# A change to a kernel

A Trainium2 kernel in raw Bass. Each change is traced through the code before it is run; then its result is given, and at the end why.

## The inputs

From the reference program:

~~~python
D_MODEL = 1024
BATCH = 1
SEQ = 512
DEPTH = 2
PLE_DIM = 256
HEAD_DIM = 64
SB_WIDTH = D_MODEL // 4
SB_HEADS = SB_WIDTH // HEAD_DIM
MLA_WIDTH = D_MODEL // 2
MLA_HEADS = MLA_WIDTH // HEAD_DIM
MLA_NOPE_DIM = 64
MLA_ROPE_DIM = 32
MLA_V_DIM = HEAD_DIM
MLA_Q_RANK = 384
MLA_KV_RANK = 256
CONV_WIDTH = D_MODEL // 4
CONV_K = 3
MIX_WIDTH = SB_WIDTH + MLA_WIDTH + CONV_WIDTH
IN_SIZES = (SB_WIDTH, SB_WIDTH, SB_WIDTH,
            MLA_Q_RANK, MLA_KV_RANK, MLA_ROPE_DIM,
            CONV_WIDTH, CONV_WIDTH, CONV_WIDTH)
IN_WIDTH = sum(IN_SIZES)
D_FF = 2816
Q_BLOCK = 128
ROPE_BASE = 10000.0
EPS = 1e-6
NEG_INF = -1e30
N_HEADS_A = 12
N_KV_A = 4
IDX_HEADS = 8
IDX_DIM = 64
IDX_ROPE_DIM = 32
TOPK_MAX = 256
DIL_PATTERNS = ((128, 1), (512, 4), (2048, 16))
HEADS_PER_DIL = 4
N_MEM_HEADS = 4
MEM_TOKENS = 256
D_FF_2 = ((8 * D_MODEL // 3 + 255) // 256) * 256
BLK = 128
ROPE_THETA = 10000.0
NEG = -1e30
A_IN = sum(A_SIZES)
B_IN = sum(B_SIZES)
def setup_inputs(seed=0):
    out = dict(first_inputs(seed))
    for name, value in second_inputs(seed + 1).items():
        if name != "x":
            out[name + "_2"] = value
    return out
def setup_inputs(seed=0):
    import zlib
    import numpy as np
    out = dict(_drawn_inputs(seed))
    spreads = {}
    factors = {'g_mla_q': 6.565,
     'g_mla_kv': 4.512,
     'g_ple_pre': 3.488,
     'l0_norm_mix_2': 7.922,
     'l0_norm_mem_2': 8.0,
     'l0_norm_ffn_2': 7.766,
     'l1_norm_mix_2': 8.0,
     'l1_norm_mem_2': 22.373,
     'l1_norm_ffn_2': 21.551}
    for name, (base, spread) in spreads.items():
        noise = np.random.default_rng([zlib.crc32(name.encode()), seed]).standard_normal(out[name].shape)
        drawn = base * np.exp(spread * noise) if base else spread * noise
        out[name] = __import__('jax').numpy.asarray(drawn.astype(out[name].dtype))
    for name, factor in factors.items():
        out[name] = (out[name] * factor).astype(out[name].dtype)
    return out
~~~

## The kernel

This version passes the check below. Parts that the changes do not touch are left out, as marked.

~~~python
from contextlib import ExitStack, contextmanager
import numpy as np
import concourse.bass as bass
from concourse import mybir
P = 128
D, S, DEPTH = 1024, 512, 2
KD = D // P
QB = S // P
PLE = 256
HD = 64
FF = 2816
KF = FF // P
# ... lines 13 to 64 left out
    def full(self, s, k=1):
        self.items[s.name] = self.items.get(s.name, 0) + k
        return self._value(s) + self.credit.get(s.name, 0)
# ... lines 68 to 86 left out
def program(nc, A, trips):
    ctx = ExitStack()
    at = [-(-nc.sbuf_base // 32) * 32]
# ... lines 90 to 123 left out
    stat = sb("stat", [P, 8, 4])
# ... lines 125 to 128 left out
    raw = [sb(f"raw{j}", [P, TILES * P], offset=o) for j, o in enumerate(slot_at)]
    WL = [sb(f"WL{j}", [P, TILES * P], F32R, offset=o) for j, o in enumerate(slot_at)]
    WH = [sb(f"WH{j}", [P, TILES * P], F32R, offset=o + 4 * KB) for j, o in enumerate(slot_at)]
# ... lines 132 to 146 left out
    VMEM = {"dsa": sb("VMEMa", [P, MB, 4 * HD], offset=ar + 80 * KB), "dil": sb("VMEMb", [P, MB, 4 * HD], offset=ar + 48 * KB)}
    exch = sb("exch", [P, NE], offset=ar + 44 * KB)
    ST = sb("ST", [P, 2, 2, 4 * QB], offset=ar + 44 * KB + 1088)
    XT = sb("XT", [P, 2, 2, 4 * QB], offset=ar + 44 * KB + 1344)
    XD = sb("XD", [P, 2, 2, 4 * QB], offset=ar + 44 * KB + 1600)
    XM = sb("XM", [P, 2, QB, 2 * 4 * QB], offset=ar + 44 * KB + 1856)
    XN = sb("XN", [P, 2, 4 * QB], offset=ar + 44 * KB + 2880)
    XF = sb("XF", [P, 2, 4 * QB], offset=ar + 44 * KB + 3008)
    OH = {"dsa": sb("OHa", [P, KD, S], F32R, offset=ar + 56 * KB), "dil": sb("OHb", [P, KD // 2, S], F32R, offset=ar + 56 * KB), "mla": HH}
    OL = {"dsa": sb("OLa", [P, KD, S], F32R, offset=ar + 16 * KB), "dil": sb("OLb", [P, KD // 2, S], F32R, offset=ar + 64 * KB), "mla": HL}
    OH["mem_dil"], OL["mem_dil"] = OH["dil"], OL["dil"]
    PH = sb("PH", [P, 2, S], F32R, offset=HHo + 12 * KB)
    PL = sb("PL", [P, 2, S], F32R, offset=HLo + 12 * KB)
    PRAW = sb("PRAW", [P, 2, S], offset=HLo + 8 * KB)
    NRAW = sb("NRAW", [P, KD, MEM], offset=Yo)
    PR = sb("PR", [P, 8 * S], offset=Yo)
    PR2 = sb("PR2", [P, 8 * S], offset=HLo)
    PRM = sb("PRM", [P, 8 * MEM], offset=SQo)
    PRT = {"mla": sb("PRTa", [P, 4 * S], offset=SQo)}
    PRT["dsa"] = PRT["dil"] = PRT["mem_dil"] = sb("PRTb", [P, 8 * S], offset=HHo)
    SBE = [sb("SBE0", [P, 2, S], offset=SQo), sb("SBE1", [P, 2, S], offset=ar + 52 * KB)]
    SBL = sb("SBL", [P, 2, 10 * P], offset=Yo)
    SBW = sb("SBW", [P, 2, 10 * P], offset=HHo + 4 * KB)
    POSI = sb("POSI", [P, S], I32, offset=HLo)
    POSF = sb("POSF", [P, S], offset=HLo + 2 * KB)
    ARG = sb("ARG", [P, 2, S], offset=HLo + 4 * KB)
    newF = sb("newF", [P, 2, S], offset=HHo)
    newI = sb("newI", [P, 2, S], offset=HHo + 4 * KB)
    PA, PB, PC, PD = (ctx.enter_context(nc.psum_tensor(f"ps{x}", [P, 2, S], F32)) for x in "ABCD")
    MS_Y, MS_X = PD[:, 0], PD[:, 1]
    credit = {}
    def sem(name, start=0):
        credit[name] = start
        return ctx.enter_context(nc.semaphore(name))
    landed = [sem(f"w_landed{j}") for j in range(RING + 2)]
    w_hi = sem("w_hi")
    w_split = sem("w_split")
    piece_used = sem("piece_used", AHEAD)
    x_in = [sem(f"x_in{k}") for k in range(4)]
    vec_in, cf_in, consts_in = sem("vec_in"), sem("cf_in"), sem("consts_in")
    consts_ok = sem("consts_ok")
    vec_ok = sem("vec_ok")
    dve_step = sem("dve_step")
    act_step = sem("act_step")
    x_ready, x_held = sem("x_ready"), sem("x_held")
    hh_ready, hl_ready = sem("hh_ready"), sem("hl_ready")
    sq_ready, sq_used = sem("sq_ready"), sem("sq_used", 2)
    xs_ready, xsum_ready = sem("xs_ready"), sem("xsum_ready")
    xms_ready = sem("xms_ready")
    rs_ready, ry_ready = sem("rs_ready"), sem("ry_ready")
    ysq_ready, yss_step, out_free = sem("ysq_ready"), sem("yss_step"), sem("out_free", 2)
    ms_ready = sem("ms_ready")
    gs_ready, sg_ready, hf_ready, hidh_ready, hid_ready = map(sem, ("gs_ready", "sg_ready", "hf_ready", "hidh_ready", "hid_ready"))
    gu_free = sem("gu_free")
    yb_ready = sem("yb_ready")
    pj_done = sem("pj_done", 2)
    vt_ready, vt_done = sem("vt_ready"), sem("vt_done", 2)
    z_ready, zl_ready, zsp_ready, e_ready, w_ready = map(sem, ("z_ready", "zl_ready", "zsp_ready", "e_ready", "w_ready"))
    sbo_ready = sem("sbo_ready")
    cv_ready = sem("cv_ready")
    oh_ready, ol_ready = sem("oh_ready"), sem("ol_ready")
    ch_ready, cl_ready = sem("ch_ready"), sem("cl_ready")
    rc_ready = sem("rc_ready")
    mla_done = sem("mla_done")
# ... lines 211 to 216 stand in the diff
    xm_ready, x_got, x_taken, xd_ready, xe_ready = map(sem, ("xm_ready", "x_got", "x_taken", "xd_ready", "xe_ready"))
    p_in, p_ready = sem("p_in"), sem("p_ready")
    em_done = sem("em_done")
    mem_in, late_in = sem("mem_in"), sem("late_in")
    pos_in, tab_saved = sem("pos_in"), sem("tab_saved")
    tab_arg, tab_ok = sem("tab_arg"), sem("tab_ok")
    out_done = sem("out_done")
    saved = {k: nc.dram_tensor(f"table_{k}", (P, 2, S), F32, kind="Internal").ap() for k in "FI"}
    ident, tri, onen = cf[:, C_ID:C_ID + P], cf[:, C_TRI:C_TRI + P], cf[:, C_ONEN:C_ONEN + P]
    W_AT = DEPTH * NV
    w_col = lambda c: VALL[:, W_AT + c:W_AT + c + 1]
    v_col = lambda c: VL[:, c:c + 1]
    C_CONV, C_SQ, C_SK, C_SV, C_CQ, C_KR = 0, 8, 10, 12, 14, 19
    MIX_CHUNKS = [C_CQ + i for i in range(6)] + [C_CONV + i for i in range(6)] + [C_SV, C_SV + 1, C_SQ, C_SK, C_SQ + 1, C_SK + 1]
    SB_V_AT, TURNED_AT = 15, 9
    def mla_rows():
        for c in range(MH // 2):
            for b in range(QB):
                for half in range(2):
                    h, n, cols = 2 * c + half, (b + 1) * P, slice(b * P, (b + 1) * P)
                    r, t = slice(64 * half, 64 * half + 64), slice(32 * (h % 4), 32 * (h % 4) + 32)
                    yield h, None, [(QM[r, c, cols], PROJ[r, c, 0:n], None, 0, 0, n),
                                    (QM[t, 4 + h // 4, cols], PROJ[t, C_KR, 0:n], mb[:, M_CAUSAL:M_CAUSAL + P], b * P, 0, n)], \
                        [VTM[:, j, h * HD:(h + 1) * HD] for j in range(b + 1)], cols
    def dsa_rows():
        for b in range(QB):
            for c in range(6):
                for half in range(2):
                    r = slice(64 * half, 64 * half + 64)
                    kv = 2 * (c // 3) + half
                    n = (b + 1) * P
                    yield 2 * c + half, PROJ[r, c, b * P:(b + 1) * P], \
                        [(PROJ[r, 6 + c // 3, 0:n], SEL[b][:, :], 0, 0, n)], \
                        [VT[:, 0, j, kv * HD:(kv + 1) * HD] for j in range(b + 1)], slice(c % 3 * P, (c % 3 + 1) * P)
    DIL_PAIRS = [(c, b) for c in range(2) for b in range(QB)]
    dil_bank = lambda j, x: (PA, PB)[j % 2][:, x]
    dil_first = lambda b: 0 if b > 0 else P
    dil_stat = lambda c, b, x: (2 * c + x) * QB + b
    dil_part = lambda b, g: slice(dil_first(b), 2 * P) if g == 0 else slice(2 * P, S)
    def dil_probs(j, x):
        i = 2 * j + x
        return (PR, PR2)[i // 8][:, i % 8 * S:(i % 8 + 1) * S]
    def dil_turns(j):
        b = DIL_PAIRS[j][1]
        return [(x, k) for x in range(2) for k in range(0 if b > 0 else 1, 4)]
    def dil_values(c, b, x, k):
        hc = slice((2 * c + x) * HD, (2 * c + x + 1) * HD)
        return (VT[:, 0, b - 1 + k, hc], slice(b * P, (b + 1) * P)) if k < 2 else (VT[:, k - 1, b, hc], slice(b, S, QB))
    dil_turned_at = lambda j, i: (j % 4 * 8 + i) * P
    dil_turn_bank = lambda t: (PC, PA)[t % 4 // 2][:, t % 2]
    def mem_rows(first_q, values):
        for c in range(2):
            for b in range(QB):
                for h in (2 * c, 2 * c + 1):
                    r = slice(64 * (h % 2), 64 * (h % 2) + 64)
                    yield h, PROJ[r, first_q + h // 2, b * P:(b + 1) * P], \
                        [(KVM[r, h // 2, :], None, 0, 0, MEM)], \
                        [values[:, j, h * HD:(h + 1) * HD] for j in range(MB)], slice(b * P, (b + 1) * P)
    CHUNKS = {"dsa": [10, 11, 12, 13, 14, 15] + list(range(10)) + [16, 17], "dil": list(range(IN_DIL))}
    QUERIES = {"dsa": [0, 1, 2, 3, 4, 5, 16, 17], "dil": [0, 1, 6, 7, 12, 13, 18, 19]}
    INDEX, FIRST_STEPS = 8, 9
    SELECTION = [(1, k) for k in range(FIRST_STEPS)]
    SELECTION += [(b, k) for k in range(2 * TOPK // 8) for b in (1, 2) if b == 2 or k >= FIRST_STEPS]
# ... lines 280 to 285 left out
    RAN = {"mla": lambda: list(mla_rows()), "dsa": lambda: list(mem_rows(16, VMEM["dsa"])) + list(dsa_rows()),
# ... lines 287 to 289 left out
    def out_groups(which):
        if which != "dsa":
# ... lines 292 to 305 left out
    START_FILL = {"mla": 2 * S - P, "dsa": 2 * S, "mem_dil": 2 * S}
    def score_bank(which, i):
        return (PA, PB)[i % 4 // 2][:, i % 2]
    def probs(which, i):
        if which == "mem_dil":
            return PRM[:, i % 8 * MEM:(i % 8 + 1) * MEM]
        return PR[:, i % 8 * S:(i % 8 + 1) * S]
# ... lines 313 to 315 left out
        at = pair % turned_slots(which) * 2 * S + block * P
# ... lines 317 to 319 left out
    def row_width(row):
        return max(seg[-2] + seg[-1] for seg in row[2])
# ... lines 322 to 326 left out
    def rope_list(which):
# ... lines 328 to 331 left out
        if which == "dsa":
            return [(PROJ[:, c], P, tabF, C_PFULL) for c in range(8)]
        return [(PROJ[:, 6 * g + c], P, tabF, C_PFULL) for g in range(3) for c in range(4)]
    def v_list(which):
# ... lines 336 to 339 left out
        if which == "dsa":
            return [([PROJ[:, 8 + c, b * P:(b + 1) * P] for b in range(QB)], VT[:, 0, :, c * P:(c + 1) * P]) for c in range(2)]
        if which in ("mem_dsa", "mem_dil"):
# ... lines 343 to 467 left out
    def _(pe):
# ... lines 469 to 536 left out
        def ffn(normed=True, embedding=False):
# ... lines 538 to 560 left out
            with n.loop(2):
                for m in range(4):
                    output_room(normed)
                    for q, tiles in enumerate(DOWN):
# ... lines 565 to 648 left out
        def to_tokens(which):
# ... lines 650 to 653 left out
            for v, tokens in enumerate(v_list(which)):
                to_token(tokens, v)
        def to_token(tokens, v):
            pe.wait_ge(vt_done, n.room(vt_done))
            for b, s in enumerate(tokens[0]):
                t = pe.transpose(PC[:, v % 2, b * P:(b + 1) * P], s, ident)
            t.then_inc(vt_ready, 1)
        def stick_breaking_and_latent_heads():
# ... lines 662 to 709 left out
            def turn_latents(c):
# ... lines 711 to 719 left out
                for b, src in enumerate(v_list("mla")[c][0]):
# ... lines 721 to 744 left out
        def rotate(ropes, first=0):
            for v, (src, rows, tab, perm) in enumerate(ropes):
                pe.wait_ge(rot_done, n.room(rot_done))
                pe.matmul(PC[0:rows, (first + v) % 2], cf[0:rows, perm:perm + rows], src[0:rows], start=True, stop=True).then_inc(rot_ready, 1)
        def dil_scores():
# ... lines 750 to 753 left out
            for j, (c, b) in enumerate(DIL_PAIRS):
# ... lines 755 to 758 left out
                for x, r in enumerate(rows):
                    pe.matmul(dil_bank(j, x)[:, dil_first(b):2 * P], PROJ[r, c, b * P:(b + 1) * P], PROJ[r, 2 + c, near],
                              start=True, stop=False, skip_group_check=True)
                for g in (1, 2):
                    for x, r in enumerate(rows):
# ... lines 764 to 772 left out
            n.full(p_exp, 2 * len(DIL_PAIRS))
        def dil_exchange():
            pe.wait_ge(xm_ready, n.full(xm_ready))
            for layout, at in ((0, E_TO_STEP), (1, E_TO_BLOCK)):
                mm = pe.matmul(MS_X[:, layout * P:(layout + 1) * P], exch[:, at:at + P], XM[:, layout].rearrange("p r n -> p (r n)"),
                               start=layout == 0, stop=layout == 1, skip_group_check=True)
            mm.then_inc(x_got, 1)
        def dil_weigh():
            base, out_base = n.now(pt_done), n.now(ol_ready)
            turns, weighed = 0, 0
            for j in range(len(DIL_PAIRS) + 2):
                if j < len(DIL_PAIRS):
                    blocks = dil_turns(j)
                    pe.wait_ge(p_norm, n.full(p_norm, 2))
                    for g, m in groups(len(blocks)):
                        pe.wait_ge(pt_done, base + max(turns - 3, 0))
                        for i, (x, k) in enumerate(blocks[g:g + m]):
                            t = pe.transpose(dil_turn_bank(turns)[:, i * P:(i + 1) * P], dil_probs(j, x)[:, k * P:(k + 1) * P], ident)
                        t.then_inc(pt_ready, 1)
                        turns += 1
                if j >= 2:
                    c, b = DIL_PAIRS[j - 2]
                    blocks = dil_turns(j - 2)
                    if j == 2:
                        pe.wait_ge(ol_ready, out_base)
                    weighed += len(groups(len(blocks)))
                    pe.wait_ge(pt_done, base + weighed)
                    for i in sorted(range(len(blocks)), key=lambda i: (blocks[i][1], blocks[i][0])):
                        x, k = blocks[i]
                        v, cols = dil_values(c, b, x, k)
                        at = dil_turned_at(j - 2, i)
                        mm = pe.matmul(PD[64 * x:64 * x + 64, c, cols], v, PRT["dil"][:, at:at + P], start=b == 0 and k == 1,
                                       stop=b == QB - 1 and k == 3, skip_group_check=True)
                    mm.then_inc(pv_done, 1)
            n.room(pt_done, turns)
            n.full(ol_ready, 2)
        def attend(which):
            pairs = pairs_of(which)
            ahead, late = ahead_of(which)
            pe.wait_ge(rot_done, n.now(rot_done))
            pe.wait_ge(vt_done, n.now(vt_done))
            exp_base, out_base, turned_base = n.now(p_exp), n.now(ol_ready), n.now(pt_done)
            turns, weighed, group = 0, 0, 0
            ends = [g[0] for g in out_groups(which)]
            def scores(j):
                if j == ahead and which in START_FILL:
                    keep_clock(PC[:, 0], START_FILL[which])
                if j >= ahead or which == "mem_dil":
                    pe.wait_ge(p_exp, exp_base + 2 * (j - ahead) + 2)
                if which == "dsa" and j >= MEM_PAIRS and (j - MEM_PAIRS) % 6 == 0:
                    pe.wait_ge(sel_ready, n.full(sel_ready))
                last = len(pairs[j][0][2]) - 1
                for s in range(last + 1):
                    for x, (h, q, segs, values, cols) in enumerate(pairs[j]):
                        qa, key, mask, at_mask, at_key, w = (q, *segs[s]) if q is not None else segs[s]
                        mm = pe.matmul(score_bank(which, 2 * j + x)[:, at_key:at_key + w], qa, key, start=s == 0,
                                       stop=s == last and mask is None, skip_group_check=True)
                for x, (h, q, segs, values, cols) in enumerate(pairs[j]):
                    for seg in segs:
                        mask, at_mask = seg[-4], seg[-3]
                        if mask is not None:
                            mm = pe.matmul(score_bank(which, 2 * j + x)[:, at_mask:at_mask + mask.shape[-1]], identb[:], mask,
                                           start=False, stop=True, skip_group_check=True)
# ... lines 836 to 842 stand in the diff
                    for b in range(m):
                        t = pe.transpose(PC[:, turns % 2, b * P:(b + 1) * P], blocks[g + b], ident)
                    t.then_inc(pt_ready, 1)
                    turns += 1
            def weigh(j):
                nonlocal weighed, group
                if j == 0:
                    pe.wait_ge(ol_ready, out_base)
                elif j in ends:
                    group += 1
                    if group >= 2:
                        pe.wait_ge(ol_ready, out_base + group - 1)
                weighed += len(groups(pair_blocks(pairs[j])))
                pe.wait_ge(pt_done, turned_base + weighed)
                blocks = len(pairs[j][0][3])
                for b in range(blocks):
                    for x, (h, q, segs, values, cols) in enumerate(pairs[j]):
                        o = PD[64 * x:64 * x + 64, group % 2, cols]
                        mm = pe.matmul(o, values[b], turned(which, j, x * blocks + b), start=b == 0, stop=b == blocks - 1,
                                       skip_group_check=True)
                mm.then_inc(pv_done, 1)
            for j in range(len(pairs) + late + 1):
                if j < len(pairs):
                    scores(j)
                if which == "mem_dil" and j == 1:
                    dil_exchange()
                if which == "mem_dil" and j == 6:
                    pe.wait_ge(x_taken, n.full(x_taken))
                if 0 <= j - late < len(pairs):
                    turn_pair(j - late)
                if j - late - 1 >= 0:
                    weigh(j - late - 1)
            n.full(p_exp, 2 * len(pairs))
            n.full(ol_ready, len(ends))
        def out_projection(which, normed=True):
            pe.wait_ge(ol_ready, n.now(ol_ready))
            pe.wait_ge(pt_done, n.now(pt_done))
            with n.loop(KD // 4):
                for j in range(4):
                    output_room(normed)
                    pe.wait_ge(w_split, n.full(w_split))
                    piece(next_slot(), PC[:, j % 2], OH[which], OL[which], KD)
            if normed:
                mean_square_y()
        def memory_squares(step):
            squares(KD, MEM, out=MS_Y, some=(2 * step, 2 * step + 1))
        def next_piece(p, between=()):
            pe.wait_ge(pj_done, n.room(pj_done))
            pe.wait_ge(w_split, n.full(w_split))
            slot, at = next_slot(), 0
            for stop, then in (*between, (KD, None)):
                if stop > at:
                    piece(slot, PA[:, p % 2], HH[:, at:], HL[:, at:], stop - at, at == 0, stop == KD, first_tile=at,
                          done=piece_used if stop == KD else None)
                at = stop
                if then is not None:
                    then()
        def project_dsa():
            used = n.now(lr_used)
            def logits(i):
                pe.wait_ge(lr_used, n.room(lr_used, 2))
                for i in (i, i + 1):
                    b, h = LOGITS[i]
# ... lines 906 to 914 left out
            def rotate_chunk(c):
                src, rows, tab, perm = rope_list("dsa")[c]
# ... lines 917 to 986 left out
        for kind in ("dsa", "dil"):
            if kind == "dsa":
# ... lines 989 to 991 left out
                to_tokens("dsa")
                attend("dsa")
# ... lines 994 to 999 left out
            if kind == "dsa":
                out_projection("dsa", False)
# ... lines 1002 to 1013 left out
    def _(act):
# ... lines 1015 to 1030 left out
        def rstd(src, out, size, ready, extra=0.0, w=S):
            act.activation(out[:, 0:w], src[:, 0:w], ACT.Ln, scale=-1.0 / size, bias=epsc[:, 0:1]).then_inc(act_step, 1)
            act.wait_ge(act_step, n.full(act_step))
            act.activation(out[:, 0:w], out[:, 0:w], ACT.Exp, scale=-0.5, bias=0.0 if not extra else lnsc[:, 0:1]).then_inc(ready, 1)
        def embed(m):
            done = piece_used if m % 4 == 3 else part_done
            act.wait_ge(done, n.full(done))
            act.activation(PROJ[:, m], em_bank(m), ACT.Copy).then_inc(em_done, 1)
        def pre_norm(gain, embedding=False):
            for k in range(KD):
                act.wait_ge(x_ready, n.full(x_ready))
                if gain is not None:
                    act.activation(HH[:, k], X[:, k], ACT.Copy, scale=gain(k)).then_inc(hh_ready, 1)
# ... lines 1044 to 1048 left out
        def input_norm(gain):
            for k in range(KD):
# ... lines 1051 to 1054 left out
                act.activation(x_bank(k), X[:, k], ACT.Copy).then_inc(x_held, 1)
                act.activation(HH[:, k], X[:, k], ACT.Copy, scale=gain(k)).then_inc(hh_ready, 1)
# ... lines 1057 to 1068 left out
        def squares(chunks, bank, size, out, extra=0.0, w=S):
            for k, c in enumerate(chunks):
# ... lines 1071 to 1074 left out
        def ffn(normed=True, layer=None):
            tables_for(ACT.Silu)
            with n.loop(KF // 2) as i:
                for j in range(2):
# ... lines 1079 to 1082 left out
                    act.activation(HIDH[:, bass.ds(2 * i + j, 1)].rearrange("p a n -> p (a n)"), US[:, j], ACT.Copy).then_inc(hidh_ready, 1)
# ... lines 1084 to 1086 left out
            if layer is not None:
# ... lines 1088 to 1090 left out
                act.activation(PH[:], PRAW[:], ACT.Copy).then_inc(p_ready, 1)
# ... lines 1092 to 1101 left out
        def outputs(pieces, tabs=()):
            if tabs:
                tables_for(ACT.Sin)
            for m in range(KD):
# ... lines 1106 to 1109 left out
                act.activation(Y[:, m], PC[:, m % 2], ACT.Copy).then_inc(out_free, 1)
# ... lines 1111 to 1121 left out
        def to_tokens(which):
            for v, tokens in enumerate(v_list(which)):
                to_token(tokens, v)
        def to_token(tokens, v):
# ... lines 1126 to 1128 left out
            act.activation(dst, bank, ACT.Copy).then_inc(vt_done, 1)
        def dil_exponentials():
            tokens = v_list("mem_dil") + v_list("dil")
            for j, (c, b) in enumerate(DIL_PAIRS):
# ... lines 1133 to 1144 left out
        def dil_weigh():
            used_base, turns = n.now(pv_done), 0
            for j in range(len(DIL_PAIRS) + 2):
                if j < len(DIL_PAIRS):
                    if j >= 4:
                        act.wait_ge(pv_done, used_base + j - 3)
                    for g, m in groups(len(dil_turns(j))):
                        at = dil_turned_at(j, g)
                        act.wait_ge(pt_ready, n.full(pt_ready))
                        act.activation(PRT["dil"][:, at:at + m * P], dil_turn_bank(turns)[:, 0:m * P], ACT.Copy).then_inc(pt_done, 1)
                        turns += 1
                if j >= 2 and (j - 1) % 4 == 0:
                    c = (j - 2) // 4
                    act.wait_ge(pv_done, used_base + j - 1)
                    act.activation(OH["dil"][:, c], PD[:, c], ACT.Copy).then_inc(oh_ready, 1)
            n.full(pv_done, len(DIL_PAIRS))
        def stick_breaking():
            def log1p(i):
                e = sb_exp(i)
                act.wait_ge(z_ready, n.full(z_ready))
                act.activation(e, sb_bank(i), ACT.Abs).then_inc(act_step, 1)
                act.wait_ge(act_step, n.full(act_step))
                act.activation(e, e, ACT.Exp, scale=-1.0).then_inc(act_step, 1)
                act.wait_ge(act_step, n.full(act_step))
                act.activation(e, e, ACT.Ln, bias=1.0).then_inc(zl_ready, 1)
            def weight(i):
                act.wait_ge(e_ready, n.full(e_ready))
                if i == 2 * QB:
                    act.wait_ge(sbo_ready, n.full(sbo_ready))
                act.activation(SBW[:, i % 2, sb_part(i)], sb_bank(i), ACT.Exp).then_inc(w_ready, 1)
            act.wait_ge(pj_done, n.now(pj_done) - 2)
            for u in range(len(SB_PAIRS) + 1):
                units, older = ((2 * u, 2 * u + 1) if u < len(SB_PAIRS) else (), (2 * u - 2, 2 * u - 1) if u > 0 else ())
                for i in units:
                    log1p(i)
                for i in older:
                    weight(i)
                if u % 2 == 0 and u < MH:
                    act.wait_ge(vt_ready, n.full(vt_ready))
                    act.activation(v_list("mla")[u // 2][1], latent_value_bank(u // 2).rearrange("p (b c) -> p b c", c=P),
                                   ACT.Copy).then_inc(vt_done, 1)
            act.wait_ge(sbo_ready, n.full(sbo_ready))
            for c in range(2):
                act.activation(HH[:, c], PD[:, c], ACT.Copy).then_inc(oh_ready, 1)
            for c in range(2):
                act.wait_ge(cv_ready, n.full(cv_ready))
                act.activation(HH[:, 6 + c], T[:, c], ACT.Copy).then_inc(oh_ready, 1)
        def attend(which):
            pairs = pairs_of(which)
            ahead, late = ahead_of(which)
            used_base, turns = n.now(pv_done), 0
            def exponentials(j):
                for x, row in enumerate(pairs[j]):
                    i, w = 2 * j + x, row_width(row)
                    if x == 0:
                        act.wait_ge(nm_ready, n.full(nm_ready, 2))
                    act.activation(probs(which, i)[:, 0:w], score_bank(which, i)[:, 0:w], ACT.Exp, bias=stat[:, i % 8, 0:1],
                                   accum_out=stat[:, i % 8, 1:2]).then_inc(p_exp, 1)
            def copy_turned(j):
                nonlocal turns
                slots = turned_slots(which)
                if j >= slots:
                    act.wait_ge(pv_done, used_base + j - slots + 1)
                for g, m in groups(pair_blocks(pairs[j])):
                    at = j % slots * 2 * S + g * P
# ... lines 1210 to 1220 stand in the diff
                if group is not None:
                    act.wait_ge(pv_done, used_base + j - late)
                    out, bank = heads_out(OH, PD[:, group % 2], which, group)
                    act.activation(out, bank, ACT.Copy).then_inc(oh_ready, 1)
            n.full(pv_done, len(pairs))
        act.wait_ge(vec_in, 16)
        act.wait_ge(consts_ok, 1)
        input_norm(lambda k: w_col(W_FIRST + k))
        with n.loop(DEPTH) as layer:
            act.wait_ge(vec_ok, n.full(vec_ok))
            ffn()
            residual(lambda k: v_col(V_PRE_MIX + k))
            n.full(piece_used, IN_A)
            act.wait_ge(pj_done, n.full(pj_done, 6))
            squares([PROJ[:, C_CQ + c] for c in range(KQ)], MS_Y, QR, RY, extra=1.0)
            squares([PROJ[:, C_CQ + KQ + c] for c in range(KKV)], MS_X, KVR, YSS)
            for c in range(KQ + KKV):
                act.activation(CH[:, c], PROJ[:, C_CQ + c], ACT.Copy, scale=v_col(V_MQ + c)).then_inc(ch_ready, 1)
            to_tokens("sb")
            n.full(pj_done, IN_A - 6)
            stick_breaking()
            n.full(piece_used, MH)
            attend("mla")
            outputs(1)
            residual(lambda k: v_col(V_PRE2 + k))
            ffn(layer=layer)
            residual(lambda k: v_col(V_PRE_PLE + k), embedding=True)
            n.full(piece_used, KD)
            tables_for(ACT.Sigmoid)
            for m in range(KD + 1):
                if m < KD:
                    act.wait_ge(pj_done, n.full(pj_done))
                    act.nop(nofuse=True)
                    act.activation(ple_bank(m), ple_bank(m), ACT.Sigmoid).then_inc(sg_ready, 1)
                if m > 0:
                    act.wait_ge(yb_ready, n.full(yb_ready))
                    if 2 < m < KD:
                        act.wait_ge(yss_step, n.full(yss_step))
                    act.nop(nofuse=True)
                    act.activation(gate_square(m - 1), Y[:, m - 1], ACT.Square).then_inc(ysq_ready, 1)
            n.full(yss_step)
            tables_for(LOG_EXP)
            residual(lambda k: v_col(V_NEXT + k))
        for kind in ("dsa", "dil"):
            pieces = IN_DSA if kind == "dsa" else IN_DIL
            n.full(piece_used, pieces + 4)
            n.full(pj_done, pieces + 4)
            load(NRAW[:], A["mem"], mem_in)
            load(tabF[:], saved["F"], late_in)
            load(*((tabI[:], saved["I"]) if kind == "dsa" else (exch[:], A["exch"])), late_in)
            act.wait_ge(mem_in, n.full(mem_in, 16))
            squares([NRAW[:, k] for k in range(KD)], MS_Y, D, YSS, w=MEM)
            def memory_high(k):
                gain = w_col((W_MEM0 if kind == "dsa" else W_MEM1) + k)
                if kind == "dsa":
                    act.activation(NRAW[:, k], NRAW[:, k], ACT.Copy, scale=gain).then_inc(act_step, 1)
                    act.wait_ge(act_step, n.full(act_step))
                    act.activation(NH[:, k], NRAW[:, k], ACT.Copy).then_inc(ch_ready, 1)
                else:
                    act.activation(NH[:, k], NRAW[:, k], ACT.Copy, scale=gain).then_inc(ch_ready, 1)
            if kind == "dsa":
                act.wait_ge(vt_ready, n.full(vt_ready))
                act.activation(WIT[:], index_weight_bank.rearrange("p (b c) -> p b c", c=P)[:, :, 0:IDXH],
                               ACT.Copy, scale=float(IDXH ** -0.5 * HD ** -0.5)).then_inc(vt_done, 1)
                for i, (b, h) in enumerate(LOGITS):
# ... lines 1286 to 1293 left out
            if kind == "dsa":
                to_tokens("mem_dsa")
                to_tokens("dsa")
                attend("dsa")
# ... lines 1298 to 1301 left out
            n.full(piece_used, KD if kind == "dsa" else KD // 2)
            pre_norm(lambda k: w_col((W_FFN0 if kind == "dsa" else W_FFN1) + k))
            ffn(False)
            pre_norm((lambda k: w_col(W_MIX1 + k)) if kind == "dsa" else None)
    @block.vector
    def _(dve):
# ... lines 1308 to 1313 left out
        def step(ins):
            ins.then_inc(dve_step, 1)
            dve.wait_ge(dve_step, n.full(dve_step))
# ... lines 1317 to 1336 left out
        def sum_squares():
            dve.wait_ge(xs_ready, n.full(xs_ready, KD))
            step(dve.tensor_tensor(Y[:, 0:4], Y[:, 0:4], Y[:, 4:8], ALU.add))
            step(dve.tensor_tensor(Y[:, 0:2], Y[:, 0:2], Y[:, 2:4], ALU.add))
            dve.tensor_tensor(Y[:, 0], Y[:, 0], Y[:, 1], ALU.add).then_inc(xsum_ready, 1)
        def plain_residual(per, gain):
            def sum_square(k):
# ... lines 1344 to 1348 left out
                ins = dve.tensor_tensor(Y[:, 0], Y[:, 0], Y[:, k], ALU.add)
# ... lines 1350 to 1372 left out
        def ffn(normed=True, embedding=False):
# ... lines 1374 to 1395 left out
            if normed:
# ... lines 1397 to 1399 left out
                step(dve.tensor_copy(POSF[:], POSI[:]))
# ... lines 1401 to 1428 left out
        def stick_breaking_and_latent_heads():
# ... lines 1430 to 1435 left out
            def latent_pieces(m):
# ... lines 1437 to 1440 left out
                if m % 2 == 1:
                    dve.tensor_tensor(QM[:, c], PC[:, 0], RY[:], ALU.mult)
                    ins = dve.tensor_tensor(PROJ[:, c], PC[:, 1], YSS[:], ALU.mult)
                else:
                    if c < 2:
                        dve.tensor_tensor(QM[:, 4 + c], PC[:, 1], RY[:], ALU.mult)
                    ins = dve.tensor_tensor(PROJ[:, C_SV + c], PC[:, 0], YSS[:], ALU.mult)
                ins.then_inc(mla_done, 1)
                n.full(mla_done)
            e_base = n.now(e_ready)
            for u in range(len(SB_PAIRS)):
                if u < 2:
                    softplus(2 * u)
                latent_pieces(u)
                if u >= 2:
                    softplus(2 * u)
                softplus(2 * u + 1)
                if u in (0, 2):
                    turn([(QM[:, 4 + u // 2], P, tabM, C_PMLA)], PD[:, 1])
            n.full(e_ready, len(SB_UNITS))
            for c in range(2):
                low_of(PD[:, c], c)
            for c in range(2):
                low_of(T[:, c], 6 + c)
        def low_of(src, c, which="mla"):
            dve.wait_ge(oh_ready, n.full(oh_ready))
            dve.tensor_tensor(OL[which][:, c], src, OH[which][:, c], ALU.subtract).then_inc(ol_ready, 1)
        def convolution_step(c, k):
            b, g, h = PROJ[:, C_CONV + c], PROJ[:, C_CONV + 2 + c], PROJ[:, C_CONV + 4 + c]
            y = T[:, c]
            tap = lambda k: v_col(V_CONV + 2 * k + c)
            if k > 0:
                dve.wait_ge(dve_step, n.now(dve_step))
            if k == 0:
                ins = dve.tensor_tensor(g, g, h, ALU.mult)
            elif k == 1:
                ins = dve.tensor_scalar(y, g, tap(2), None, ALU.mult)
            elif k == 2:
                ins = dve.scalar_tensor_tensor(out=y[:, 1:], in0=g[:, :S - 1], scalar=tap(1), in1=y[:, 1:], op0=ALU.mult, op1=ALU.add)
            elif k == 3:
                ins = dve.scalar_tensor_tensor(out=y[:, 2:], in0=g[:, :S - 2], scalar=tap(0), in1=y[:, 2:], op0=ALU.mult, op1=ALU.add)
            else:
                dve.tensor_tensor(y, y, b, ALU.mult).then_inc(cv_ready, 1)
                return
            ins.then_inc(dve_step, 1)
            n.full(dve_step)
        def turn(ropes, bank=None, first=0):
            for v, (src, rows, tab, perm) in enumerate(ropes):
                dve.wait_ge(rot_ready, n.full(rot_ready))
                got = (PC[:, (first + v) % 2] if bank is None else bank)[0:rows]
                dve.tensor_tensor(got, got, tab[0:rows, 1], ALU.mult).then_inc(dve_step, 1)
                n.full(dve_step)
                step(dve.tensor_tensor(src[0:rows], src[0:rows], tab[0:rows, 0], ALU.mult))
                dve.tensor_tensor(src[0:rows], src[0:rows], got, ALU.add).then_inc(rot_done, 1)
                n.full(rot_done)
        def latent_low(c):
            dve.wait_ge(ch_ready, n.full(ch_ready))
            dve.scalar_tensor_tensor(out=CL[:, c], in0=PROJ[:, C_CQ + c], scalar=v_col(V_MQ + c), in1=CH[:, c],
                                     op0=ALU.mult, op1=ALU.subtract).then_inc(cl_ready, 1)
        def attend(which, steps=None):
            pairs = pairs_of(which)
            ahead, late = ahead_of(which)
            def peak(j):
                at = 2 * j % 8
                w = row_width(pairs[j][0])
                dve.wait_ge(s_ready, n.full(s_ready))
                dve.tensor_reduce(stat[:, at:at + 2, 0:1], (PA, PB)[j % 2][:, :, 0:w], AX.X, ALU.max,
                                  negate=True).then_inc(nm_ready, 2)
# ... lines 1509 to 1516 stand in the diff
                if which == "mem_dil" and j in (1, 2, 4):
                    (dil_spread, dil_gather, dil_factors)[(1, 2, 4).index(j)]()
                if j < len(pairs):
                    peak(j)
                if steps is not None:
                    selection_steps(steps(j))
                if 0 < j <= len(pairs):
                    normalize(j - 1)
                group = ended_group(which, j - late)
                if group is not None:
                    dve.wait_ge(oh_ready, n.full(oh_ready))
                    low, bank = heads_out(OL, PD[:, group % 2], which, group)
                    high, bank = heads_out(OH, PD[:, group % 2], which, group)
                    dve.tensor_tensor(low, bank, high, ALU.subtract).then_inc(ol_ready, 1)
        def dil_peaks():
            for j, (c, b) in enumerate(DIL_PAIRS):
                both = ST[:, :, 0].rearrange("p g (h b) -> p h g b", b=QB)[:, 2 * c:2 * c + 2, :, b:b + 1]
                banks = (PA, PB)[j % 2][:, :, :].rearrange("p x (g n) -> p x g n", g=2)
                dve.wait_ge(s_ready, n.full(s_ready))
                if b > 0:
                    dve.tensor_reduce(both, banks, AX.X, ALU.max, negate=True).then_inc(nm_ready, 1)
                else:
                    dve.tensor_reduce(both[:, :, 0], banks[:, :, 0, P:2 * P], AX.X, ALU.max, negate=True)
                    dve.tensor_reduce(both[:, :, 1], banks[:, :, 1], AX.X, ALU.max, negate=True).then_inc(nm_ready, 1)
        def dil_spread():
            dve.wait_ge(p_exp, n.full(p_exp, 2 * len(DIL_PAIRS)))
            for layout, col in ((0, E_STEP), (1, E_BLOCK)):
                for i in range(QB):
                    ins = dve.tensor_scalar(XM[:, layout, i], ST[:, layout].rearrange("p k n -> p (k n)"), exch[:, col + i:col + i + 1],
                                            None, ALU.mult)
            ins.then_inc(xm_ready, 1)
        def dil_gather():
            dve.wait_ge(x_got, n.full(x_got))
            for layout, src, col in ((1, MS_X[:, 0:P], E_BLOCK), (0, MS_X[:, P:2 * P], E_STEP)):
                got = src.rearrange("p (a k h n) -> p a k h n", a=QB, k=2, h=4)
                out = XT[:, layout].rearrange("p k (h a) -> p a k h", a=QB)
                for i in range(QB):
                    one = exch[:, col + i:col + i + 1]
                    if i == 0:
                        ins = dve.tensor_scalar(out, got[:, :, :, :, i], one, None, ALU.mult)
                    else:
                        ins = dve.scalar_tensor_tensor(out=out, in0=got[:, :, :, :, i], scalar=one, in1=out, op0=ALU.mult, op1=ALU.add)
                    step(ins)
            dve.sem_inc(x_taken, 1)
            step(dve.tensor_tensor(XN[:], ST[:, :, 0], XT[:, :, 0], ALU.min))
            dve.tensor_tensor(XD[:, 0], XN[:], ST[:, :, 0], ALU.subtract)
            dve.tensor_tensor(XD[:, 1], XN[:], XT[:, :, 0], ALU.subtract).then_inc(xd_ready, 1)
        def dil_factors():
            dve.wait_ge(xe_ready, n.full(xe_ready))
            step(dve.tensor_tensor(XN[:], XD[:, 0], ST[:, :, 1], ALU.mult))
            step(dve.tensor_tensor(XF[:], XD[:, 1], XT[:, :, 1], ALU.mult))
            step(dve.tensor_tensor(XN[:], XN[:], XF[:], ALU.add))
            step(dve.reciprocal(XN[:], XN[:]))
            step(dve.tensor_tensor(XF[:], XD[:, 0], XN[:], ALU.mult))
        def dil_normalize():
            for j, (c, b) in enumerate(DIL_PAIRS):
                for x in range(2):
                    at = dil_stat(c, b, x)
                    for g in range(2):
                        p = dil_probs(j, x)[:, dil_part(b, g)]
                        ins = dve.tensor_scalar(p, p, XF[:, g, at:at + 1], None, ALU.mult)
                    ins.then_inc(p_norm, 1)
            for c in range(2):
                low_of(PD[:, c], c, "dil")
        def take(kind, p):
            m = CHUNKS[kind][p]
            dve.wait_ge(piece_used, n.full(piece_used))
            dve.scalar_tensor_tensor(out=PROJ[:, m], in0=mix_bank(p) if kind == "dsa" or p < 2 else PA[:, p % 2],
# ... lines 1585 to 1587 left out
        def memory_low(kind, some=range(KD)):
            for k in some:
                dve.wait_ge(ch_ready, n.full(ch_ready))
                dve.scalar_tensor_tensor(out=NL[:, k], in0=NRAW[:, k], scalar=w_col((W_MEM0 if kind == "dsa" else W_MEM1) + k),
# ... lines 1592 to 1598 left out
        def logit(i):
# ... lines 1600 to 1605 left out
            else:
                ins = dve.scalar_tensor_tensor(out=score[b][:], in0=got, scalar=WIT[:, b, h:h + 1],
# ... lines 1608 to 1610 left out
            if h == 0:
# ... lines 1612 to 1614 left out
                step(dve.tensor_tensor(d, d, MASKED, ALU.add))
# ... lines 1616 to 1631 left out
        def angle(inv, tab, t):
            x, y = ARG[:, 0], ARG[:, 1]
            quarter, shift = ((0.25, np.pi / 2), (0.0, 0.0))[t]
            step(dve.tensor_scalar(x, POSF[:], w_col(W_INV + inv), None, ALU.mult))
            step(dve.tensor_scalar(y, x, 1.0 / TWO_PI, quarter, ALU.mult, ALU.add))
            step(dve.tensor_scalar(y, y, ROUND, None, ALU.add))
            step(dve.tensor_scalar(y, y, ROUND, None, ALU.subtract))
            for part in (PI_A, PI_B, PI_C):
                step(dve.scalar_tensor_tensor(out=x, in0=y, scalar=-part, in1=x, op0=ALU.mult, op1=ALU.add))
            step(dve.tensor_scalar(x, x, float(shift), 3.14159250, ALU.add, ALU.min))
# ... lines 1642 to 1699 left out
        for kind in ("dsa", "dil"):
            dve.wait_ge(rs_ready, n.full(rs_ready))
            if kind == "dsa":
# ... lines 1703 to 1716 left out
                ropes = rope_list("dsa")
# ... lines 1718 to 1737 left out
                attend("dsa", lambda j: 2 if j < 12 else 1)
# ... lines 1739 to 1763 left out
            plain_residual((1, 1) if kind == "dsa" else (0, 1), lambda k: w_col((W_FFN0 if kind == "dsa" else W_FFN1) + k))
            ffn(False)
            plain_residual((3, 3), (lambda k: w_col(W_MIX1 + k)) if kind == "dsa" else None)
# ... lines 1767 to 1770 left out
def constants():
# ... lines 1772 to 1777 left out
    for col, (c, starts, half) in enumerate(((C_PMLA, (0, 32, 64, 96), ROPE // 2), (C_PFULL, (0, 64), HD // 2), (C_PIDX, (0, 64), 16))):
# ... lines 1779 to 1800 left out
    at = 0
# ... lines 1802 to 1908 left out
~~~

## The check

Each version is built for the chip and then run in the instruction-level simulator with its race detector on. The run must end, and the outputs must be finite and agree with the reference within bounds. A version can fail by a data race, a semaphore race, a deadlock, NaN or inf, wrong values, a read of memory that it has not written, or a refusal by the build. The simulator fills memory that was never written with NaN and refuses most reads of bytes that still belong to an earlier tile.

## Change 1, to the kernel above

~~~diff
--- before.py
+++ after.py
@@ -211,6 +211,7 @@
     rot_ready, rot_done = sem("rot_ready"), sem("rot_done", 2)
     s_ready, nm_ready, p_exp, p_norm, pt_ready, pv_done = map(sem, ("s_ready", "nm_ready", "p_exp", "p_norm", "pt_ready", "pv_done"))
     pt_done = sem("pt_done", 2)
+    inv_ready, odd_norm = sem("inv_ready"), sem("odd_norm")
     part_done = sem("part_done")
     lg_ready, lr_ready, lr_used = sem("lg_ready"), sem("lr_ready"), sem("lr_used", 4)
     sel_ready, mask_ready = sem("sel_ready"), sem("mask_ready")
@@ -836,7 +837,9 @@
                 mm.then_inc(s_ready, 1)
             def turn_pair(j):
                 nonlocal turns
-                pe.wait_ge(p_norm, n.full(p_norm, 2))
+                if which == "dsa":
+                    pe.wait_ge(odd_norm, n.full(odd_norm))
+                pe.wait_ge(p_norm, n.full(p_norm, 1 if which == "dsa" else 2))
                 blocks = [probs(which, 2 * j + x)[:, b * P:(b + 1) * P] for x in range(2) for b in range(len(pairs[j][x][3]))]
                 for g, m in groups(len(blocks)):
                     pe.wait_ge(pt_done, n.room(pt_done))
@@ -1210,11 +1213,20 @@
                     act.wait_ge(pt_ready, n.full(pt_ready))
                     act.activation(PRT[which][:, at:at + m * P], PC[:, turns % 2, 0:m * P], ACT.Copy).then_inc(pt_done, 1)
                     turns += 1
+            def normalize_odd(j):
+                i, w = 2 * j + 1, row_width(pairs[j][1])
+                p = probs(which, i)[:, 0:w]
+                act.wait_ge(inv_ready, n.full(inv_ready))
+                act.activation(p, p, ACT.Copy, scale=stat[:, i % 8, 2:3]).then_inc(odd_norm, 1)
+            if which != "dsa":
+                n.full(inv_ready, len(pairs))
             for j in range(len(pairs) + late + 1):
                 if which == "mem_dil" and j == 3:
                     dil_exchange()
                 if j < len(pairs):
                     exponentials(j)
+                if which == "dsa" and 0 < j <= len(pairs):
+                    normalize_odd(j - 1)
                 if 0 <= j - late < len(pairs):
                     copy_turned(j - late)
                 group = ended_group(which, j - late)
@@ -1509,8 +1521,9 @@
             def normalize(j):
                 at = 2 * j % 8
                 dve.wait_ge(p_exp, n.full(p_exp, 2))
-                step(dve.reciprocal(stat[:, at:at + 2, 2:3], stat[:, at:at + 2, 1:2]))
-                for x, row in enumerate(pairs[j]):
+                dve.reciprocal(stat[:, at:at + 2, 2:3], stat[:, at:at + 2, 1:2]).then_inc(inv_ready, 1)
+                dve.wait_ge(inv_ready, n.full(inv_ready))
+                for x, row in enumerate(pairs[j][:1] if which == "dsa" else pairs[j]):
                     p = probs(which, 2 * j + x)[:, 0:row_width(row)]
                     dve.tensor_scalar(p, p, stat[:, at + x, 2:3], None, ALU.mult).then_inc(p_norm, 1)
             for j in range(len(pairs) + late + 1):
~~~

### Trace

1. The diff, hunk by hunk.
   - Hunk 1: two semaphores, `inv_ready` and `odd_norm`, both start at 0.
   - Hunk 2 (PE, `turn_pair`): for "dsa" a wait on `odd_norm`, one per pair, and `p_norm` counted 1 per pair instead of 2.
   - Hunk 3 (ACT, `attend`): `normalize_odd(j)` scales `probs(which, 2j+1)` in place by `stat[:, i % 8, 2:3]`; called for "dsa" in trip j for pair j-1, after `exponentials(j)` and before `copy_turned(j - late)`. For other kinds the `inv_ready` count is advanced by `len(pairs)`.
   - Hunk 4 (DVE, `normalize`): the reciprocal increments `inv_ready` instead of `dve_step`; DVE waits on it; for "dsa" only the even row is multiplied.

2. Counts of `inv_ready`. One increment per `normalize`, for every kind. `mla_rows` yields 2·4·2 = 16 rows... that product is c, b, half with c in `range(MH // 2)`; MH is not printed, but with the reference's 8 MLA heads it is 4·4·2 = 32 rows, 16 pairs. ACT advances by `len(pairs)` inside the same `DEPTH` loop body in which its `attend("mla")` stands, so after two layers both sides stand at 32. For "dsa", 16 memory rows plus 4·6·2 = 48 make 64 rows, 32 pairs; ACT then waits for 33, 34, ..., 64, matching DVE's increments 33 to 64. For "mem_dil", 8 pairs are counted on both. Is the advance doubled or missed for "dsa"? No: `if which != "dsa"` and the per-trip `n.full(inv_ready)` are exclusive.

3. Counts of `odd_norm` and `p_norm`. ACT increments `odd_norm` once per dsa pair, and PE waits 1 to 32 in turn. DVE increments `p_norm` once per dsa pair through `pairs[j][:1]`, and PE advances by 1. For other kinds both sides use 2, and the later `dil_weigh` reads `n.full(p_norm, 2)` against one increment per x in `dil_normalize`. The base after dsa is equal on both sides: 32 less than before on each. Each new semaphore has one incrementing engine, so no increment from elsewhere can stand in for another.

4. The removed `step`. It gave one `dve_step` increment and one counted wait; both vanish together, so later `n.now(dve_step)` still matches. The read of `stat[:, at + x, 2:3]` by the next `tensor_scalar` needs a completion wait, since the Trainium skill (VectorE: DVE Perf Modes) states that the drain does not make a same-engine read-after-write safe for a `[P,1]` scalar. `dve.wait_ge(inv_ready, n.full(inv_ready))` supplies it, because the increment rides on the reciprocal itself.

5. ACT reads of `normalize_odd(j)`. Does the Copy read `probs` before its own earlier Exp has landed? Exp of pair j increments `p_exp`; DVE waits `n.full(p_exp, 2)` for both rows, then issues the reciprocal, whose completion satisfies ACT's `inv_ready` wait. So the Exp of row 2j+1 has completed, and so has the write of `stat[..., 2:3]`. The width is `row_width(pairs[j][1])`, the same as Exp wrote, so no unwritten column is read. For the first dsa pair that is columns 0:256 of slot 1; for a late pair with b = 3 it is 0:512.

6. Who reads the scaled odd row. PE `turn_pair(j)` waits `odd_norm` for pair j and `p_norm` for the even row before any transpose. The even row is slot 2j % 8 and the odd is 2j+1 % 8, disjoint `S`-column ranges of `PR`, so DVE and ACT scaling at once do not overlap.

7. Reuse after four pairs. `probs` and `stat` rotate by 8 rows. `exponentials(j+4)` overwrites the odd slot of pair j. The value of `late` stands in lines left out. What the printed lines show: Exp(j+4) already had to follow the transposes of pair j in the passing code, through `act.wait_ge(pt_ready, ...)` in an earlier `copy_turned`; PE now issues those transposes only after `odd_norm` for j. So the ACT in-place write precedes the overwrite by a semaphore chain, not only by the queue.

8. The scale column. Reciprocal(j+4) overwrites `stat[:, i % 8, 2:3]`, which ACT now reads for pair j. Before, only DVE read it. Reciprocal(j+4) stands behind `p_exp` of pair j+4, whose Exp is issued on ACT after `normalize_odd(j)` and after the `pt_ready` wait of step 7, itself behind `odd_norm` of j. Thus the ACT read has ended. Sums: `accum_out` of pair j+4 writes column 1 after `nm_ready` for j+4, which comes from a DVE `peak` issued after DVE's `inv_ready` wait for j. Maxima: `peak(j+4)` writes column 0 after DVE waited `p_exp` for j. No open read remains.

9. Deadlock, first trips. Trip 0: PE scores(0), DVE peak(0), ACT exponentials(0); no normalisation. Trip 1: PE scores(1), DVE peak(1), ACT exponentials(1); DVE normalize(0) needs only `p_exp` of pair 0, then ACT `normalize_odd(0)` gets `inv_ready`. With late = 0, PE would wait in trip 0 for a normalisation that needs peak(1), hence scores(1): that would already hang the passing code over `p_norm`, so late is at least 1.
   Middle trip 10: PE scores(10) may wait for `p_exp` of an older pair, issued on ACT ahead of any wait added in trip 10. Then turn_pair(10 - late) needs `odd_norm` of that pair, issued on ACT by trip 11 - late, at most trip 10 and ahead of `copy_turned(10 - late)`. So ACT never waits on `pt_ready` before giving PE what it needs.
   Does DVE's selection work stall the chain? It precedes `normalize` in the trip as before, and DVE's `oh_ready` wait comes after normalize(j-1), so ACT can reach its copy.
   Last: at j = 32, beyond `exponentials`, `0 < j <= len(pairs)` gives normalize_odd(31) on ACT and normalize(31) on DVE. Pair 31 is turned by PE in trip 31 + late, at or after 32. All 32 increments arrive.

10. Added delay on ACT: `normalize_odd(j-1)` now waits for DVE between Exp(j) and `copy_turned`. `scores(j+1)` depends on Exp of an older pair, which is already issued, so this costs time without closing a cycle.

11. Legality. `ACT.Copy` with an AP scale of shape `[P, 1]` is already the form in `act.activation(HH[:, k], X[:, k], ACT.Copy, scale=gain(k))`. Input and output are the same SBUF bytes, fp32, elementwise; `act.activation(e, e, ACT.Exp, scale=-1.0)` is such a write too. The Trainium skill (ScalarE: Activation LUTs) says copy is filler in every table set, so Exp's set keeps serving it and results stay an fp32 product by the same reciprocal. Two more semaphores are small against the 256 on the core, of which some are reserved; the total cannot be formed as RING is unprinted.

12. Weighing. No fault was found. The riskiest new access is ACT's read of `stat[:, i % 8, 2:3]` against the reciprocal four pairs later; PE's `pe.wait_ge(odd_norm, n.full(odd_norm))` before the transposes, with ACT's `pt_ready` wait ahead of the reused slot's Exp, closes it. The residue is the counter class's unseen loop arithmetic and the unseen value of `late`. The forecast is that the version passes.

Verdict before the run: it passes the check (chance of passing: 90 in 100).

### Result

The version passed the check. It also gave the right result on a Trainium2 chip.

## Why change 1 passed

A near version failed with a semaphore race:

~~~text
SemaphoreRace: DVE (I-14818) increments semaphore 163:p_norm from 66 to 67 and is not ordered after PE (I-6880)'s wait for it >= 66, which can be met by Activation (I-11866) (incremented it to 66) and also by this update: on hardware the wait may pass after either.
~~~

From that version to this one:

~~~diff
--- before.py
+++ after.py
@@ -212,5 +212,5 @@
     s_ready, nm_ready, p_exp, p_norm, pt_ready, pv_done = map(sem, ("s_ready", "nm_ready", "p_exp", "p_norm", "pt_ready", "pv_done"))
     pt_done = sem("pt_done", 2)
-    inv_ready = sem("inv_ready")
+    inv_ready, odd_norm = sem("inv_ready"), sem("odd_norm")
     part_done = sem("part_done")
     lg_ready, lr_ready, lr_used = sem("lg_ready"), sem("lr_ready"), sem("lr_used", 4)
@@ -838,5 +838,7 @@
             def turn_pair(j):
                 nonlocal turns
-                pe.wait_ge(p_norm, n.full(p_norm, 2))
+                if which == "dsa":
+                    pe.wait_ge(odd_norm, n.full(odd_norm))
+                pe.wait_ge(p_norm, n.full(p_norm, 1 if which == "dsa" else 2))
                 blocks = [probs(which, 2 * j + x)[:, b * P:(b + 1) * P] for x in range(2) for b in range(len(pairs[j][x][3]))]
                 for g, m in groups(len(blocks)):
@@ -1216,5 +1218,5 @@
                 p = probs(which, i)[:, 0:w]
                 act.wait_ge(inv_ready, n.full(inv_ready))
-                act.activation(p, p, ACT.Copy, scale=stat[:, i % 8, 2:3]).then_inc(p_norm, 1)
+                act.activation(p, p, ACT.Copy, scale=stat[:, i % 8, 2:3]).then_inc(odd_norm, 1)
             if which != "dsa":
                 n.full(inv_ready, len(pairs))
~~~

The easiest place to break is PE's wait in `turn_pair("dsa")`, because two engines now scale the rows of one pair: DVE the even row, ACT the odd one. The near version let both increment `p_norm` and waited with `n.full(p_norm, 2)`. The two mla layers leave `p_norm` at 2·32 = 64. For dsa pair 0 the wait is therefore >= 66, meant as one DVE and one ACT increment.

DVE's next even-row multiply does not depend on ACT's odd-row Copy of pair 0. It needs `p_exp` of pair 1, and `exponentials(1)` is issued on ACT ahead of `normalize_odd(0)`. It also follows `peak(2)` on DVE, hence `scores(2)`, which PE issues before its wait for pair 0 only if `late` is at least 2; `late` is not printed, but the missing order in the message implies this. DVE can thus supply the 66th increment while the odd row is still unscaled. The message names exactly this: Activation took `p_norm` to 66, and DVE's unordered increment could also meet the wait.

Here `.then_inc(odd_norm, 1)` gives ACT its own counter. PE waits `odd_norm` once and `p_norm` once per dsa pair, so for each count only one engine's increment can meet it. The rule, that a wait must not be satisfiable by either of two unordered increments, comes from the message. The version passed the simulator and, separately, gave the right result on the chip.

The trace in hindsight. The forecast was right. Step 3 decided it: "Each new semaphore has one incrementing engine", with PE taking one `odd_norm` and one `p_norm` per dsa pair. Recounted: 16 mla pairs in each of two layers, 32 dsa pairs, 8 mem_dil pairs, and `inv_ready` 33 to 64 for dsa; the message's 66 agrees with a base of 64. Step 2's "2·4·2 = 16 rows" is false for mla; the step itself replaced it with 32. Steps 7 to 9 rested on the unprinted `ahead` and `late`; step 7's order needs pair j's turned copy before the Exp of pair j+4. The passing run settles that doubt for the simulator, and the chip run showed right values. Step 12 ranked the `stat` column riskiest, whereas the near run broke on the shared count.

To carry over. When half of a counted job moves to another engine, check whether the first engine's next increment can complete a wait meant for the second engine's; a separate semaphore per engine, each waited for, removes that ambiguity here.
